# A change to a kernel

A Trainium2 kernel in raw Bass. Each change is traced through the code before it is run; then its result is given, and at the end why.

## The inputs

From the reference program:

~~~python
D_MODEL = 1024
BATCH = 1
SEQ = 512
DEPTH = 1
DEC_BATCH = 8
DEC_SEQ = 4
PAST_LEN = 2048
PAGE_SIZE = 128
D_MIX = D_MODEL
NSA_WIDTH = D_MIX // 2
GM_WIDTH = D_MIX - NSA_WIDTH
HEAD_DIM = 64
N_HEADS = NSA_WIDTH // HEAD_DIM
N_KV = 2
HPG = N_HEADS // N_KV
KV_WIDTH = N_KV * HEAD_DIM
L_BLK = 64
N_SEL = 16
WINDOW = 512
WIN_QBLK = 128
SEL_QBLK = 16
CMP_HIDDEN = 2 * HEAD_DIM
GM_DIM = 64
GM_GROUPS = GM_WIDTH // GM_DIM
CHUNK = 128
N_EGROUPS = 4
EXPERTS_PER_GROUP = 4
N_EXPERTS = N_EGROUPS * EXPERTS_PER_GROUP
TOP_K = 2
EXPERT_HIDDEN = 512
N_PROJ = NSA_WIDTH + 6 * KV_WIDTH + 3 * N_HEADS + 2 * GM_WIDTH
EPS = 1e-6
NEG_INF = -1e30
kernel_name = 'hymba_gmlp_nsa_hmoe_step'
~~~

The reference program's inputs, by name, type and shape:

~~~text
x_prompt: float32 [1, 512, 1024]
x_sample: float32 [8, 4, 1024]
cache_cmp_kv: float32 [1, 160, 128, 2, 2, 64]
cache_sel_kv: float32 [1, 160, 128, 2, 2, 64]
state_win_kv: float32 [1, 8, 512, 2, 2, 64]
page_table: int32 [8, 16]
norm1_g: float32 [1, 1024]
w_in: float32 [1, 1024, 2328]
pe_cmp: float32 [1, 2, 64, 64]
w_cmp1: float32 [1, 2, 4096, 128]
w_cmp2: float32 [1, 2, 128, 64]
gm_ln_g: float32 [1, 8, 64]
gm_ln_b: float32 [1, 8, 64]
w_spatial: float32 [1, 8, 128, 128]
b_spatial: float32 [1, 8, 128]
out_norm_g: float32 [1, 1024]
w_out: float32 [1, 1024, 1024]
norm2_g: float32 [1, 1024]
w_router_group: float32 [1, 1024, 4]
b_router_group: float32 [1, 4]
w_router_expert: float32 [1, 1024, 16]
b_router_expert: float32 [1, 16]
w_gate_e: float32 [1, 16, 1024, 512]
w_up_e: float32 [1, 16, 1024, 512]
w_down_e: float32 [1, 16, 512, 1024]
final_norm_g: float32 [1024]
~~~

## The kernel

This version passes the check below. Parts that the changes do not touch are left out, as marked.

~~~python
from contextlib import ExitStack
import numpy as np
import concourse.bass as bass
from concourse import mybir
F32 = mybir.dt.float32
I32 = mybir.dt.int32
U32 = mybir.dt.uint32
ALU = mybir.AluOpType
ACT = mybir.ActivationFunctionType
AX = mybir.AxisListType.X
P = 128
D = 1024
KD = D // P
SEQ = 512
NB, NT = 8, 4
NS = NB * NT
TOK = SEQ + NS
# ... lines 18 to 20 left out
H, HD, G, HPG = 8, 64, 2, 4
# ... lines 22 to 24 left out
PBLK = SEQ // L
# ... lines 26 to 29 left out
GM = 8
CUT = [(0, 512), (512, 1024), (1024, 1304), (1816, 2328), (1304, 1816)]
BLK_Q, BLK_KC, BLK_KW, BLK_V, BLK_U = range(5)
WIN_SLOT = (4, 5, 4, 5, 5)
WIN_AT = (0, 0, 1024, 0, 0)
WIN_LOADS = (0, 16, 16, 32, 48)
STATE_LOADS, WOUT_LOADS = (32, 64), (48, 80)
SEL_SLOT = (0, 1, 2, 3)
STATE_SLOT = (4, 5)
NPROJ = 2328
E, EH = 16, 512
FE = EH // P
# ... lines 42 to 59 stand in the diff
SLOT = 4096
CURW = NS
SELW = PAST + CURW
WINW = WIN + CURW
C_ID, C_ONE, C_TRI, C_IE = 0, 128, 256, 384
C_SX = C_IE + E
C_HS = C_SX + E - FIXED
C_SG = C_HS + P
C_SO = C_SG + 256
# ... lines 69 to 83 left out
def slopes():
    return np.exp2(-np.arange(1, H + 1, dtype=np.float64))
def constants():
    c = np.zeros((P, C_ND), np.float32)
    p = np.arange(P)
    c[:, C_ID:C_ID + P] = np.eye(P)
# ... lines 90 to 104 left out
    for i in range(PT):
        for hh in range(H):
            at = i * 64 + hh * PBLK
            dist = (i * P + p)[:, None] - ((np.arange(PBLK) + 1) * L - 1)[None, :]
            c[:, C_PB + at:C_PB + at + PBLK] = np.where(dist >= 0, slopes()[hh] * dist, BIG)
            c[:, C_PM + at:C_PM + at + PBLK] = dist >= 0
    now = PAST + t
    c[:, C_SB:C_SB + BLKS] = slope[:, None] * (now[:, None] - ((np.arange(BLKS) + 1) * L - 1))
    c[p, C_VM + p % 64 // PBLK] = 1
    q = np.arange(NS)
    c[:NS, C_WS:C_WS + NS] = (q[:, None] // NT == q // NT) & (q[:, None] <= q)
    c[:, C_IE:C_IE + E] = np.arange(E)
    for hh in range(H):
        own = slice(64 * (hh // HPG), 64 * (hh // HPG) + 64)
        c[own, C_QF + hh % HPG] = slopes()[0] / slopes()[hh]
        c[own, C_QI + hh % HPG] = slopes()[hh] / slopes()[0]
        c[:, C_SL + hh] = slopes()[hh] / slopes()[0]
    c[:, C_OF:C_OF + L] = -slope[:, None] * np.arange(L)
    c[:, C_BL:C_BL + BLKS] = slope[:, None] * (now[:, None] - L * np.arange(BLKS))
    back = t[:, None] - (q % NT)[None, :]
    mine = (q // NT)[None, :] == b[:, None]
# ... lines 126 to 137 stand in the diff
    i = np.arange(BLKS)
    earlier = (i[None, :] < i[:, None]).astype(np.float32).reshape(1, -1)
    return c, alibi, np.repeat(earlier, P, 0)
def hybrid_layer(nc, t, o):
    scratch_h2 = nc.dram_tensor("h2_rows", (TOK, D), F32, kind="Internal").ap()
    scratch_x3 = nc.dram_tensor("x3_rows", (TOK + CAP, D), F32, kind="Internal").ap()
    with ExitStack() as ctx:
# ... lines 145 to 147 left out
        def sem(name):
            if name not in sems:
                sems[name] = ctx.enter_context(nc.semaphore(name))
            return sems[name]
        ring = sb("ring", [P, 6, SLOT])
        xr = sb("xr", [P, 5120])
        qT = sb("qT", [P, HPG, TOK])
        ksT = sb("ksT", [P, TOK])
        kwT = sb("kwT", [P, TOK])
# ... lines 157 to 160 left out
        work = sb("work", [P, 3072])
# ... lines 162 to 176 left out
        slots = qbd[:, :, :].rearrange("p b n -> p (b n)")
        slot_tokens = slots[:, 0:PASSES * E].bitcast(I32)
        slot_w = slots[:, PASSES * E:2 * PASSES * E]
# ... lines 180 to 188 left out
        pb = [ps[:, i, :] for i in range(8)]
        ident = cst[:, C_ID:C_ID + P]
# ... lines 191 to 240 left out
        xe = [ugr[:, 1024 * k:1024 * (k + 1)] for k in range(2)]
        xeT = [vnr[:, 1024 * k:1024 * (k + 1)].rearrange("p (c n) -> p c n", c=KD) for k in range(2)]
        kvf = kvn[:, :, :].rearrange("p i n -> p (i n)")
        ye = [kvf[:, 1024 * k:1024 * (k + 1)] for k in range(2)]
        qf = qT[:, :, :].rearrange("p i n -> p (i n)")
        he = [qf[:, 512 * k:512 * (k + 1)].rearrange("p (f n) -> p f n", f=FE) for k in range(2)]
        sg = [qf[:, 1024 + 512 * k:1024 + 512 * (k + 1)].rearrange("p (f n) -> p f n", f=FE) for k in range(2)]
# ... lines 248 to 258 stand in the diff
        up_spare = (kvf[:, 0:SLOT // 2], cst[:, C_HS:C_HS + SLOT // 2])
        def up_weights(n):
            if n == 1:
                return [up_spare[k // 4][:, EH * (k % 4):EH * (k % 4) + EH] for k in range(KD)]
            whole = up_slots[n % 3] if n else ring[:, WU[0], :]
            return [whole[:, EH * k:EH * k + EH] for k in range(KD)]
        def whole_weights(slot):
            return [slot[:, EH * k:EH * k + EH] for k in range(KD)]
        found_rows = work[:, 0:E]
        heavier = work[:, 256:256 + (E - FIXED) ** 2].rearrange("p (e j) -> p e j", e=E - FIXED)
        placing = work[:, 512:512 + (E - FIXED) ** 2].rearrange("p (i e) -> p i e", e=E - FIXED)
        picked = work[:, 768:768 + (E - FIXED) ** 2].rearrange("p (i e) -> p i e", e=E - FIXED)
        count_key = work[:, 1024:1024 + E - FIXED]
        rank = work[:, 1040:1040 + E - FIXED]
        caps = vcp[:, 0:E]
        excess = work[:, 1072:1072 + E]
        in_place = work[:, 1088:1088 + E - FIXED]
# ... lines 276 to 278 left out
        expert_at = ints[:, 32:32 + E - FIXED]
# ... lines 280 to 286 left out
        token_row = work[:, 0:TOK]
        rows_of_last = cst[:, C_SL:C_SL + TOK]
        down_slots = ([ring[:, 0, D * f:D * f + D] for f in range(FE)], [ring[:, 1, D * f:D * f + D] for f in range(FE)],
                      [work[:, D:2 * D], work[:, 2 * D:3 * D], xr[:, SLOT:SLOT + D], cst[:, C_HS:C_HS + D]])
        DOWN_LOADS = (16, 16, 16 * FE)
        token_row_i = kwT[:, :].bitcast(I32)
        last_slot = kwT[:, 0:1]
        def adds_to(n):
            return min(n, E - 2) if n < E else n - 2
        def y_to(n):
            if n in (E - 2, E - 1):
                at = LIGHT_CAP * (E - 1 - n)
# ... lines 299 to 305 stand in the diff
        def is_split(n):
            return cap_of(n) < CAP
        def split_before(n):
            return sum(is_split(m) for m in range(n))
        def expert_units(b, first, eng, last, ahead=None):
            def unit(e, half, par):
# ... lines 312 to 363 left out
        def _(sp):
            def load(dst, src, name):
                sp.dma_start(dst, src).then_inc(sem(name), 16)
# ... lines 367 to 373 left out
            wv = ring[:, WIN_SLOT[BLK_Q], 0:KD * (b - a)].rearrange("p (k n) -> p k n", k=KD)
# ... lines 375 to 448 left out
            def slab(name, e):
                if isinstance(e, int):
                    return t[name][e]
                return t[name][bass.ds(e, 1), :, :].rearrange("o p n -> (o p) n")
# ... lines 453 to 479 left out
            for n in range(FIXED):
                load(ring[:, n, :], slab("w_down", n), "wd_in%d" % n)
# ... lines 482 to 484 left out
            for n in range(2):
                load(gf[n], t["gf"][:, W * n:W * n + W].to_broadcast([P, W]), "vectors_in")
# ... lines 487 to 491 left out
            def expert_of(n):
                return sp.value_load(expert_at[0:1, n - FIXED:n - FIXED + 1], min_val=0, max_val=E - 1)
            placed = {FIXED: expert_of(FIXED)}
            gate_in_turn(placed[2], 2)
# ... lines 496 to 498 left out
            up_in_turn(placed[2], 2)
            for n in range(FIXED + 1, E):
                placed[n] = expert_of(n)
                if n == FIXED + 1:
                    up_in_turn(placed[n], n)
            def down_in_turn(n):
                after(sp, "y_mm", 2 * n - 4)
                if n == E - 1:
                    for f in range(FE):
                        load(down_slots[n % 3][f], slab("w_down", placed[n])[:, D * f:D * f + D], "wd_last%d" % f)
                    return
# ... lines 510 to 525 stand in the diff
                if FIXED + 1 < n <= NEAR:
                    down_in_turn(n - 2)
                if NEAR <= n < E - 1:
                    down_in_turn(n - 1)
            down_in_turn(E - 1)
            sp.wait_ge(sem("flag_ready"), 1)
            more = sp.value_load(ints[0:1, 80:81], min_val=0, max_val=1)
            with sp.If(more != 0):
                with sp.Fori(1, PASSES) as b:
                    expert_units(b, gate_up, sp, down)
            sp.wait_ge(sem("y_all"), 1)
            for i in range(TILES):
                if i == PT:
                    sp.wait_ge(sem("y_mm"), 2 * E - 2)
                load(x2[0:ROWS[i], i, :], scratch_x3[i * P:i * P + ROWS[i], :], "x3_in%d" % min(i, 3))
# ... lines 541 to 550 left out
        def _(te):
            def mm(out, lhsT, rhs, start=True, stop=True):
                return nc.tensor.matmul(out, lhsT, rhs, start=start, stop=stop)
# ... lines 554 to 594 left out
            def project(n):
# ... lines 596 to 602 left out
                wv = ring[:, WIN_SLOT[nb], WIN_AT[nb]:WIN_AT[nb] + KD * (b - a)].rearrange("p (k n) -> p k n", k=KD)
# ... lines 604 to 654 left out
            def importance(hf):
# ... lines 656 to 658 left out
                nc.tensor.transpose(pb[STREAM][0:32, 0:128], small[:, 96:128], ident).then_inc(sem("imp_mm"), 1)
            def window_turned(hf):
# ... lines 661 to 665 left out
                nc.tensor.transpose(pb[SMALL][0:32, 0:128], pwin[:, WIN:WINW], ident).then_inc(sem("win_turned"), 1)
# ... lines 667 to 677 left out
            def selected_turned(hf, m):
# ... lines 679 to 684 left out
                if m == 3:
                    nc.tensor.transpose(pb[SMALL][0:32, 0:128], psel[:, PAST:SELW], ident).then_inc(sem("sel_turned"), 1)
            def sampled_values(hf):
# ... lines 688 to 694 left out
                for m in range(4):
                    for q, (r, b) in enumerate(lanes(hf)):
                        at = 1024 * q + 512 + 128 * m
# ... lines 698 to 723 left out
            def compressed_scores(c):
# ... lines 725 to 728 left out
                for k in range(2):
                    at = (2 * c + k) * P
# ... lines 731 to 734 left out
            def compressed_turned(c):
                te.wait_ge(sem("pcp_ready"), c + 1)
                nc.tensor.transpose(pb[7][:, 128:256], xc, ident).then_inc(sem("pct_mm"), 1)
# ... lines 738 to 744 left out
            def scores(s):
# ... lines 746 to 752 left out
                for h in hs:
                    for g in range(G):
                        at = (h - hs[0]) * n
                        ins = mm(pb[g][:, at:at + n], qT[rows_of(g), h, i * P:i * P + P], kt[rows_of(g), 0:n])
                ins.then_inc(sem("score_mm"), 1)
            def turn_probs(s):
# ... lines 759 to 766 left out
                for g in range(G):
                    for k in range(len(hs)):
                        for m in range(i + 1):
                            at = P * (m * len(hs) + k)
# ... lines 771 to 937 left out
            def weights_in_slots():
                for r in range(TILES):
                    rows = ROWS[ORDER[r]]
                    for k in range(2):
                        ins = mm(pb[7][0:CAP, 128:128 + E], in_slot[0:rows, r, k, 0:CAP],
                                 slot_of[0:rows, r, k, 1, :], r == 0 and k == 0, r == PT and k == 1)
                ins.then_inc(sem("slot_mm"), 1)
            def kept_warm(count):
                for _ in range(count):
                    mm(pb[5][:, 0:C_HS], ident, cst[:, 0:C_HS])
# ... lines 948 to 967 left out
            for hh in range(H):
                for hf in range(2):
                    at = C_SO + (hf * H + hh) * NS
# ... lines 971 to 1003 left out
            positions(3)
            kept_warm(2)
            router(4)
            tokens_in_slots(2)
            tokens_in_slots(3)
            kept_warm(2)
# ... lines 1010 to 1019 stand in the diff
                for k in range(KD):
                    ins = nc.tensor.transpose(pb[k // 4][:, P * (k % 4):P * (k % 4) + cap],
                                              xe[par][0:cap, P * k:P * k + P], ident[0:cap, 0:cap])
                ins.then_inc(sem("xt_mm"), 1)
            def up_in(n):
                if n == 0:
                    te.wait_ge(sem("wu_in1"), 16)
                elif n == 1:
                    te.wait_ge(sem("spare_in"), 32)
                else:
                    te.wait_ge(sem("wu_in%d" % (n % 3)), 16 * (n // 3 + (n % 3 > 0)))
            def gate_up(e, n, par, turn, light_done=None, cap=CAP, in_turn=False):
                te.wait_ge(sem("xt_ready"), 2 * n + 2)
                if light_done is None:
                    after(te, "h_ready", n)
                else:
                    te.wait_ge(sem("hl_ready"), light_done)
                for bank, done in ((2, "g_mm"), (3, "u_mm")):
                    if bank == 3:
                        if in_turn:
                            up_in(n)
                            wv = up_weights(n)
                        else:
                            te.wait_ge(sem("wu_in%d" % par), 16 * (turn - E // 2 + len(range(par, E, 3)) + (par > 0)))
                            wv = whole_weights(ring[:, WU[par], :])
                    elif in_turn:
                        te.wait_ge(sem("wg_in%d" % (n % 3)), 16 * (n // 3 + 1))
                        wv = whole_weights(gate_slots[n % 3])
                    else:
                        te.wait_ge(sem("wg_in%d" % par), 16 * (turn - E // 2 + len(range(par, E, 3)) + 1))
                        wv = whole_weights(ring[:, WG[par], :])
                    for f in range(FE):
                        for k in range(KD):
                            ins = mm(pb[bank][:, CAP * f:CAP * f + cap], wv[k][:, P * f:P * f + P],
                                     xeT[par][:, k, 0:cap], k == 0, k == KD - 1)
                    ins.then_inc(sem(done), 1)
            def down(e, n, par, turn, cap=CAP, in_turn=False):
                te.wait_ge(sem("h_ready"), n + 1)
                if in_turn:
                    te.wait_ge(sem("wd_in%d" % (n % 3)), DOWN_LOADS[n % 3] * (n // 3 + 1))
                    wv = down_slots[n % 3]
                else:
                    te.wait_ge(sem("wd_in%d" % par), 16 * (turn - E // 2 + len(range(par, E - 1, 3)) + 1))
                    wv = down_slots[par]
                after(te, "y_out0", n - 1)
                after(te, "y_out1", n - 1)
                for c in range(2):
                    for f in range(FE):
                        ins = mm(pb[4 + 2 * par + c][0:cap, :], he[par][:, f, 0:cap], wv[f][:, W * c:W * c + W], f == 0, f == FE - 1)
# ... lines 1069 to 1077 stand in the diff
                        te.wait_ge(sem("wg_in%d" % (n % 3)), 16 * (n // 3 + 1))
# ... lines 1079 to 1085 stand in the diff
                            ins = mm(pb[bank][64 * q:64 * q + 64, 0:256], xeT[n % 2][:, k, 0:LIGHT_CAP],
                                     wv[:, k, 256 * q:256 * q + 256], k == 0, k == KD - 1)
# ... lines 1088 to 1095 stand in the diff
            def light_down(n):
# ... lines 1097 to 1104 stand in the diff
                        te.wait_ge(sem("wd_last%d" % f), 16)
                    q, c = divmod(f, 2)
                    for d in range(2):
                        ins = mm(pb[4 + 2 * (n % 2)][64 * d:64 * d + 64, :], hT_light[:, P * c + 64 * q:P * c + 64 * q + LIGHT_CAP],
                                 wv[f][:, W * d:W * d + W], f == 0, f == FE - 1)
                        if f == FE - 1:
                            ins.then_inc(sem("y_mm"), 1)
            REST = MIDDLE_CAP - 64
            def middle_gate_up(n):
                te.wait_ge(sem("xt_ready"), 2 * n + 2)
                if is_split(n - 1):
                    te.wait_ge(sem("hl_ready"), split_before(n))
                else:
                    te.wait_ge(sem("h_ready"), n)
                for bank, done in ((2, "g_mm"), (3, "u_mm")):
                    if bank == 2:
                        te.wait_ge(sem("wg_in%d" % (n % 3)), 16 * (n // 3 + 1))
                        weights = gate_slots[n % 3]
                    else:
                        up_in(n)
                        weights = up_slots[n % 3]
                    wv = weights.rearrange("p (k f) -> p k f", k=KD)
                    for k in range(KD):
                        for q in range(2):
                            mm(pb[bank][64 * q:64 * q + 64, 0:256], xeT[n % 2][:, k, 0:64],
                               wv[:, k, 256 * q:256 * q + 256], k == 0, k == KD - 1)
                    for k in range(KD):
                        for q in range(4):
                            ins = mm(pb[bank][32 * q:32 * q + REST, 256:384], xeT[n % 2][:, k, 64:MIDDLE_CAP],
                                     wv[:, k, 128 * q:128 * q + 128], k == 0, k == KD - 1)
                    ins.then_inc(sem(done), 1)
            def middle_turned(n):
                te.wait_ge(sem("hl_ready"), split_before(n) + 1)
                te.wait_ge(sem("y_out0"), n - 1)
                te.wait_ge(sem("y_out1"), n - 1)
                for c in range(3):
                    ins = nc.tensor.transpose(pb[5 + 2 * (n % 2)][:, P * c:P * c + P], h_middle[:, P * c:P * c + P], ident)
                ins.then_inc(sem("hl_turned"), 1)
            def middle_down(n):
                te.wait_ge(sem("h_ready"), n + 1)
                te.wait_ge(sem("wd_in%d" % (n % 3)), DOWN_LOADS[n % 3] * (n // 3 + 1))
                wv = down_slots[n % 3]
                for f in range(FE):
                    q, c = divmod(f, 2)
                    for d in range(2):
                        ins = mm(pb[4 + 2 * (n % 2)][64 * d:64 * d + 64, :], hT_middle[:, P * c + 64 * q:P * c + 64 * q + 64],
                                 wv[f][:, W * d:W * d + W], f == 0, f == FE - 1)
                ins.then_inc(sem("y_mm"), 1)
                for f in range(FE):
                    for d in range(4):
# ... lines 1155 to 1171 stand in the diff
                else:
                    down(n, n, n % 2, n // 2, cap_of(n), True)
# ... lines 1174 to 1179 stand in the diff
            te.wait_ge(sem("flag_ready"), 1)
            for n in range(2, E - 1):
# ... lines 1182 to 1188 stand in the diff
            last_of(E - 2)
            first_of(E - 1)
            light_turned(E - 1)
            more = te.value_load(ints[0:1, 80:81], min_val=0, max_val=1)
            last_of(E - 1)
            def last_expert_spread(i, n):
                j = SUMMED[i][n] - 1
# ... lines 1196 to 1198 left out
                if i == PT:
                    te.wait_ge(sem("x3_summed"), SUMMED[0][n])
                    for q in (2 * n, 2 * n + 1):
                        ins = mm(bank[NS * (q % 2):NS * (q % 2) + NS, 0:256], rows_of_last[:, SEQ:TOK],
                                 y_last[:, 256 * q:256 * q + 256])
                elif i in (2, 3):
                    te.wait_ge(sem("x3_in%d" % i), 16 if i < 3 else 32)
                    mm(bank, ident, x2[:, i, W * n:W * n + W], True, False)
# ... lines 1207 to 1215 left out
            with te.Else():
                te.wait_ge(sem("y_out0"), E)
                te.wait_ge(sem("y_out1"), E)
                for b in range(1, PASSES):
# ... lines 1220 to 1222 left out
                te.wait_ge(sem("slots_ready"), 1 + 2 * PASSES)
                with te.Fori(1, PASSES) as b:
                    expert_units(b, gate_up, te, down, rows_turned)
                te.wait_ge(sem("y_out0"), PASSES * E)
                te.wait_ge(sem("y_out1"), PASSES * E)
                last_experts_spread()
        @block.scalar
        def _(act):
# ... lines 1231 to 1237 left out
            def compress(s):
                for c in range(2):
# ... lines 1240 to 1245 left out
                    for b in range(2):
                        at = P * s + 64 * b
# ... lines 1248 to 1251 left out
            def samples_projected(nb, n, bank):
# ... lines 1253 to 1257 left out
                for j in range(4):
                    r = slice(NS * j, NS * j + NS)
                    if nb >= BLK_V:
                        ins = A((vn, ug)[nb - BLK_V][0:NS, PT, P * j:P * j + P], bank[r, 0:P], ACT.Gelu_apprx_tanh,
                                scale=rtok[r, PT:TILES])
# ... lines 1263 to 1269 left out
                    else:
                        keys = min(70 * j + 70, 256) - 70 * j
                        ins = A(kvn[0:NS, PT, 256 + 70 * j:256 + 70 * j + keys], bank[r, 0:keys], ACT.Copy,
                                scale=rtok[r, PT:TILES])
# ... lines 1274 to 1276 left out
            def projected(n):
# ... lines 1278 to 1283 left out
                elif nb >= BLK_V:
                    A((vn, ug)[nb - BLK_V][0:rows, i, :], bank[0:rows, :], ACT.Gelu_apprx_tanh, scale=rtok[0:rows, i:i + 1]).then_inc(sem("proj_out"), 1)
# ... lines 1286 to 1293 left out
                elif nb == BLK_KC:
# ... lines 1295 to 1297 left out
                    A(kvn[0:rows, i, 0:256], bank[0:rows, 256:512], ACT.Copy, scale=rtok[0:rows, i:i + 1]).then_inc(sem("proj_out"), 1)
                else:
                    A(kvn[0:rows, i, 256:512], bank[0:rows, 0:256], ACT.Copy, scale=rtok[0:rows, i:i + 1])
                    A(gates[0:rows, i, :], bank[0:rows, 256:280], ACT.Copy, scale=rtok[0:rows, i:i + 1]).then_inc(sem("proj_out"), 1)
# ... lines 1302 to 1339 left out
            def compressed_exp(c):
                act.wait_ge(sem("pcx_ready"), c + 1)
                A(xc, xc, ACT.Exp, scale=-1.0).then_inc(sem("pce_ready"), 1)
# ... lines 1343 to 1387 left out
            A(gates[:, :, :], gates[:, :, :], ACT.Exp, scale=-1.0).then_inc(sem("gate_exp"), 1)
# ... lines 1389 to 1425 left out
            def mixed(r):
# ... lines 1427 to 1430 left out
                for k in range(KD):
                    A(mixT[r % 2][:, k, 0:rows], pb[k // 4][:, P * (k % 4):P * (k % 4) + rows],
                      ACT.Copy, scale=vec[:, KD + k:KD + k + 1]).then_inc(sem("mixT_ready"), 1)
# ... lines 1434 to 1499 left out
            def rows_out(n):
                par = n % 2
                act.wait_ge(sem("xt_mm"), n + 1)
                after(act, "u_mm", n - 1)
                cap = cap_of(n)
                nc.scalar.copy(xeT[par][:, 0:4, 0:cap], pb[0][:, :].rearrange("p (k n) -> p k n", k=4)[:, :, 0:cap]
                               ).then_inc(sem("xt_ready"), 1)
            def silu(n):
                par = n % 2
# ... lines 1509 to 1514 stand in the diff
                if cap == MIDDLE_CAP:
                    A(sg_middle, pb[2][:, 0:384], ACT.Silu).then_inc(sem("silu"), 1)
                    return
                A(sg[par][:, :, 0:cap], pb[2][:, :].rearrange("p (f n) -> p f n", f=FE)[:, :, 0:cap], ACT.Silu).then_inc(sem("silu"), 1)
            def y_out(n):
                act.wait_ge(sem("y_mm"), 2 * n + 1)
                if n not in (E - 2, E - 1):
# ... lines 1522 to 1527 stand in the diff
                    for d in range(2):
                        ins = A(ye[par][64:MIDDLE_CAP, 256 * d:256 * d + 256], pb[5 + 2 * par][32 * d:32 * d + MIDDLE_CAP - 64, 0:256],
                                ACT.Copy, scale=slot_w_rest[32 * d:32 * d + MIDDLE_CAP - 64, n:n + 1])
                    ins.then_inc(sem("y_out0"), 1)
                    return
                A(y_to(n)[:, 0:512], pb[4 + 2 * par][0:cap, :], ACT.Copy, scale=slot_w[0:cap, n:n + 1]).then_inc(sem("y_out0"), 1)
            def experts(b):
                rows_out(E * b)
                for n in range(E * b, E * b + E - 1):
                    silu(n)
                    rows_out(n + 1)
                    if n == 1:
                        act.wait_ge(sem("slots_ready"), 3)
# ... lines 1541 to 1543 left out
                silu(E * b + E - 1)
            experts(0)
            act.wait_ge(sem("flag_ready"), 1)
            more = act.value_load(ints[0:1, 80:81], min_val=0, max_val=1)
            y_out(E - 1)
            def squares_and_roots():
                A(small[:, 159:160], cst[:, C_ONE:C_ONE + 1], ACT.Sqrt)
                def square_and_root(i):
                    if i in (2, 3):
                        act.wait_ge(sem("spread_mm"), SUMMED[i][1])
                        A(ring[:, 2 + i // 4, D * (i % 4):D * (i % 4) + D].rearrange("p (n w) -> p n w", n=2),
                          ps[:, SUM_BANK[i]:SUM_BANK[i] + 2, :], ACT.Square,
                          accum_out=small[:, 2 * i:2 * i + 1]).then_inc(sem("x3_sq"), 1)
                    else:
                        act.wait_ge(sem("x3_summed"), SUMMED[i][1] if i < 2 else 6)
                        A(ring[0:ROWS[i], 2 + i // 4, D * (i % 4):D * (i % 4) + D], x2[0:ROWS[i], i, :], ACT.Square,
# ... lines 1560 to 1567 left out
            with act.Else():
                act.wait_ge(sem("slots_ready"), 1 + 2 * PASSES)
# ... lines 1570 to 1574 left out
        def _(dve):
            V = nc.vector
            chain = [0]
            def link(ins):
                chain[0] += 1
                ins.then_inc(sem("dve_step"), 1)
                dve.wait_ge(sem("dve_step"), chain[0])
# ... lines 1582 to 1776 left out
            def bias(s):
# ... lines 1778 to 1785 left out
                for h in hs:
                    for g in range(G):
                        at = (h - hs[0]) * n
# ... lines 1789 to 1821 left out
            def combine(pair):
# ... lines 1823 to 1826 left out
                at = 376 + 8 * (pair % 4)
# ... lines 1828 to 1997 left out
            def placed(r):
# ... lines 1999 to 2049 left out
            def tokens_from(found, dst, step):
                cap, cols = found.shape
# ... lines 2052 to 2054 left out
                V.scalar_tensor_tensor(out=dst, in0=nowhere[:, 0:cols], scalar=-1.0, in1=found,
                                       op0=ALU.add, op1=ALU.add).then_inc(sem("slots_ready"), 1)
            def token_table(b):
                dve.wait_ge(sem("slot_mm"), 2 * b + 1)
                tokens_from(pb[1][0:CAP, 0:E], slot_tokens[0:CAP, E * b:E * b + E], 2 * b + 1)
            def weight_table(b):
                dve.wait_ge(sem("slot_mm"), 2 * b + 2)
                V.tensor_copy(slot_w[0:CAP, E * b:E * b + E], pb[7][0:CAP, 128:128 + E]).then_inc(sem("slots_ready"), 1)
            def fixed_tokens():
                dve.wait_ge(sem("slot_mm"), 1)
                tokens_from(pb[1][0:CAP, 0:FIXED], slot_tokens[0:CAP, 0:FIXED], 1)
                link(V.tensor_copy(found_rows, pb[1][:, 0:E]))
            def experts_ranked():
                n = E - FIXED
                link(V.scalar_tensor_tensor(out=count_key, in0=cst[:, C_IE + FIXED:C_IE + E], scalar=-1.0 / 32,
                                            in1=counts[:, FIXED:E], op0=ALU.mult, op1=ALU.add))
                link(V.tensor_tensor(heavier, count_key[:, None, :].to_broadcast([P, n, n]),
                                     count_key[:, :, None].to_broadcast([P, n, n]), ALU.is_gt))
                link(V.tensor_reduce(rank, heavier, AX, ALU.add))
                link(V.tensor_tensor(placing, rank[:, None, :].to_broadcast([P, n, n]),
                                     cst[:, C_SX:C_SX + n][:, :, None].to_broadcast([P, n, n]), ALU.is_equal))
                link(V.tensor_tensor(picked, placing,
                                     cst[:, C_IE + FIXED:C_IE + E][:, None, :].to_broadcast([P, n, n]), ALU.mult))
                link(V.tensor_reduce(in_place, picked, AX, ALU.add))
                V.tensor_copy(expert_at, in_place).then_inc(sem("experts_placed"), 1)
            def in_order(table):
                n = E - FIXED
                link(V.tensor_tensor(picked, placing, table[:, None, FIXED:E].to_broadcast([P, n, n]), ALU.mult))
                link(V.tensor_reduce(in_place, picked, AX, ALU.add))
            def placed_tables():
                in_order(found_rows)
# ... lines 2086 to 2105 stand in the diff
                V.tensor_copy(ints[:, 80:81], top).then_inc(sem("flag_ready"), 1)
                dve.wait_ge(sem("flag_ready"), 1)
            fixed_tokens()
            dve.wait_ge(sem("rt_exp"), 2)
            link(V.tensor_reduce(gsum, ge, AX, ALU.add))
            link(V.reciprocal(gsum, gsum))
# ... lines 2112 to 2118 left out
            def rows_out(n):
                par = n % 2
                dve.wait_ge(sem("xt_mm"), n + 1)
                after(dve, "u_mm", n - 1)
                cap = cap_of(n)
                V.tensor_copy(xeT[par][:, 4:8, 0:cap], pb[1][:, :].rearrange("p (k n) -> p k n", k=4)[:, :, 0:cap]
                              ).then_inc(sem("xt_ready"), 1)
            def multiplied(n):
                par = n % 2
                dve.wait_ge(sem("u_mm"), n + 1)
                dve.wait_ge(sem("silu"), n + 1)
# ... lines 2130 to 2148 stand in the diff
                ins.then_inc(sem("h_ready"), 1)
            def y_out(n):
                dve.wait_ge(sem("y_mm"), 2 * n + 2)
                if n not in (E - 2, E - 1):
# ... lines 2153 to 2158 stand in the diff
                        ins = V.tensor_scalar(ye[par][64:MIDDLE_CAP, 256 * d:256 * d + 256],
                                              pb[5 + 2 * par][32 * d:32 * d + MIDDLE_CAP - 64, 0:256],
                                              slot_w_rest[32 * d:32 * d + MIDDLE_CAP - 64, n:n + 1], None, ALU.mult)
                    ins.then_inc(sem("y_out1"), 1)
                    return
                if cap == LIGHT_CAP:
                    V.tensor_scalar(y_to(n)[:, 512:1024], pb[4 + 2 * par][64:64 + LIGHT_CAP, :],
                                    slot_w_high[64:64 + LIGHT_CAP, n:n + 1], None, ALU.mult).then_inc(sem("y_out1"), 1)
                    return
                V.tensor_scalar(y_to(n)[:, 512:1024], pb[5 + 2 * par][0:cap, :], slot_w[0:cap, n:n + 1], None, ALU.mult
                                ).then_inc(sem("y_out1"), 1)
            def last_expert_rows():
# ... lines 2171 to 2173 left out
                V.tensor_copy(last_slot[0:LIGHT_CAP, :], slot_tokens[0:LIGHT_CAP, E - 1:E])
                link(V.tensor_copy(last_slot[LIGHT_CAP:2 * LIGHT_CAP, :], slot_tokens[0:LIGHT_CAP, E - 2:E - 1]))
                V.tensor_scalar(rows_of_last, token_row, last_slot, None, ALU.is_equal
                                ).then_inc(sem("last_rows"), 1)
                dve.wait_ge(sem("last_rows"), 2)
            def experts(b):
                rows_out(E * b)
# ... lines 2181 to 2190 stand in the diff
                        split_columns(n)
                    if n == 1:
                        last_expert_rows()
                y_out(E * b + E - 2)
                multiplied(E * b + E - 1)
                if b == 0:
                    split_columns(E - 1)
# ... lines 2198 to 2250 left out
            with dve.Else():
# ... lines 2252 to 2267 left out
                dve.wait_ge(sem("slots_ready"), 1 + 2 * PASSES)
# ... lines 2269 to 2273 left out
        def _(po):
# ... lines 2275 to 2319 left out
            nc.gpsimd.iota(slot_row_i, pattern=[[1, CAP]], base=1, channel_multiplier=0).then_inc(sem("iota"), 1)
            nc.gpsimd.iota(token_row_i, pattern=[[1, TOK]], base=0, channel_multiplier=0).then_inc(sem("iota"), 1)
# ... lines 2322 to 2339 left out
            po.dma_start(scratch_x3[TOK:TOK + CAP, :], xe[0][0:CAP, :]).then_inc(sem("x2_out"), 16)
# ... lines 2341 to 2344 left out
            po.wait_ge(sem("slots_ready"), 1)
            last_token = po.to_reg(TOK - 1)
            def gathered(n):
                after(po, "xt_mm", n - 1)
                if n == FIXED:
                    po.wait_ge(sem("slots_ready"), 2)
                cap = cap_of(n)
# ... lines 2352 to 2354 left out
            def added(n):
                po.wait_ge(sem("y_out0"), n + 1)
                po.wait_ge(sem("y_out1"), n + 1)
# ... lines 2358 to 2360 left out
                cap = cap_of(n)
                po.indirect_dma_start(scratch_x3, bass.IndirectOffsetOnAxis(slot_tokens[0:cap, n:n + 1].bitcast(U32), 0),
                                      ye[n % 2][0:cap, :], None, compute_op=ALU.add, bounds_check=last_token, oob_is_err=False).then_inc(sem("y_added"), 16)
# ... lines 2364 to 2375 left out
            po.wait_ge(sem("flag_ready"), 1)
# ... lines 2377 to 2381 left out
            with po.Else():
                po.wait_ge(sem("slots_ready"), 1 + 2 * PASSES)
                for b in range(1, PASSES):
                    experts(b)
                po.wait_ge(sem("y_added"), 16 * (E * PASSES - 2))
# ... lines 2387 to 2390 left out
def _layouts(inp):
# ... lines 2392 to 2400 left out
    return {
# ... lines 2402 to 2414 left out
        "ws_s": np.tile(ws[:, :NT, :NT].transpose(2, 0, 1), (NB, 1, NB)).reshape(NS, GM * NS),
# ... lines 2416 to 2442 left out
~~~

## The check

Each version is built for the chip and then run in the instruction-level simulator with its race detector on. The run must end, and the outputs must be finite and agree with the reference within bounds. A version can fail by a data race, a semaphore race, a deadlock, NaN or inf, wrong values, a read of memory that it has not written, or a refusal by the build. The simulator fills memory that was never written with NaN and refuses most reads of bytes that still belong to an earlier tile. The race detector takes semaphore waits and drains, with what follows from them, as order. Queue order serves between TensorE's matmuls and transposes, except in the row-tile case below; on another engine it does not order a compute instruction's write after an earlier compute instruction's read, whatever the distance. It also counts as data races, when nothing orders them, two engines on one PSUM bank and 32-partition quadrant, reads included; two matmuls from different row tiles of one tiling mode into one bank and quadrant; and two Pool instructions in which different Q7 cores both read or both write the same 16 partitions, the cores being counted from each operand's start partition. A wait on an engine's compute instruction covers its earlier compute instructions. Most reads of SBUF or PSUM bytes last written under another tensor's name are refused, padding included.

## Change 1, to the kernel above

~~~diff
--- before.py
+++ after.py
@@ -42,18 +42,18 @@
 CAP = 128
 MIDDLE_CAP = 96
 LIGHT_CAP = 64
+TINY_CAP = 32
 FIXED = 2
-HEAVY = (E - FIXED) // 2
-FULL_AT = (6, 8)
-FULL = len(FULL_AT)
-PASSES = 1 + -(-(TOK - LIGHT_CAP) // CAP)
+CAPS = (64, 128, 96, 32, 96, 64, 128, 64, 128, 64, 96, 64, 96, 96, 64, 64)
+FULL, HEAVY, PLAIN = (sum(c >= least for c in CAPS[FIXED:]) for least in (CAP, MIDDLE_CAP, LIGHT_CAP))
+PASSES = 1 + -(-(TOK - TINY_CAP) // CAP)
 EPS = 1e-6
+def cap_of(n):
+    return CAPS[n] if n < E else CAP
 def is_light(n):
-    return FIXED <= n < E - 3 and n % 2 == 1 or n in (E - 2, E - 1)
-def cap_of(n):
-    if n < FIXED or n in FULL_AT or n >= E:
-        return CAP
-    return LIGHT_CAP if is_light(n) else MIDDLE_CAP
+    return cap_of(n) == LIGHT_CAP
+def is_tiny(n):
+    return cap_of(n) == TINY_CAP
 BIG = 1e30
 FAR = 1 << 20
 HALF = NB // 2
@@ -126,12 +126,8 @@
     c[:, C_CU:C_CU + NS] = np.where(mine & (back >= 0), slope[:, None] * back, BIG)
     dist = now[:, None] - (PAST - WIN + np.arange(WIN))
     c[:, C_WB:C_WB + WIN] = np.where(dist <= WIN, slope[:, None] * dist, BIG)
-    at = np.arange(FIXED, E)
-    light = np.array([is_light(n) for n in at])
-    full = np.array([cap_of(n) == CAP for n in at])
-    middle = ~light & ~full
-    c[:, C_SX:C_SX + E - FIXED] = np.select([full, middle], [np.cumsum(full) - 1, FULL + np.cumsum(middle) - 1],
-                                            HEAVY + np.cumsum(light) - 1)
+    by_size = np.argsort([-n for n in CAPS[FIXED:]], kind="stable")
+    c[:, C_SX + by_size] = np.arange(E - FIXED)
     j = np.arange(SEQ)
     back = p[:, None] - (j[None, :] - (SEQ - P))
     alibi = np.stack([np.where(back >= 0, s * back, BIG) for s in slopes()], 1).astype(np.float32)
@@ -248,11 +244,13 @@
         hT_light = qf[:, 512:768]
         sg_light = qf[:, 1536:1792]
         h_light = qf[:, 1792:2048]
+        hT_tiny, sg_tiny, h_tiny = qf[:, 512:640], qf[:, 1536:1664], qf[:, 1792:1920]
         hT_middle = qf[:, 0:384]
         sg_middle = qf[:, 1024:1408]
         h_middle = kwT[:, 0:384]
         slot_w_high = slots[:, 2 * PASSES * E:2 * PASSES * E + E]
         slot_w_rest = slots[:, 2 * PASSES * E + E:2 * PASSES * E + 2 * E]
+        slot_w_low = slots[:, 2 * PASSES * E + 2 * E:2 * PASSES * E + 3 * E]
         WG, WU, WD = (2, 4), (3, 5), (0, 1)
         gate_slots = (ring[:, 2, :], ring[:, 4, :], xr[:, 0:SLOT])
         up_slots = (ring[:, 5, :], ring[:, 3, :], tabs[:, :])
@@ -299,7 +297,7 @@
                 return y_last[at:at + LIGHT_CAP, :]
             return ye[n % 2][0:cap_of(n), :]
         def same_kind(n):
-            return cap_of(n) == cap_of(n - 1)
+            return cap_of(n) == cap_of(n - 1) or {cap_of(n), cap_of(n - 1)} == {LIGHT_CAP, TINY_CAP}
         def after(eng, name, value):
             if not isinstance(value, int) or value > 0:
                 eng.wait_ge(sem(name), value)
@@ -510,16 +508,18 @@
                 if n % 3 < 2:
                     load(ring[:, n % 3, :], slab("w_down", placed[n]), "wd_in%d" % (n % 3))
                     return
-                if n == FIXED:
-                    sp.wait_ge(sem("flag_ready"), 1)
-                    sp.wait_ge(sem("u_mm"), 2)
-                for f in range(FE):
+                for f in range(FE - 1 if n == FIXED else 0, FE):
+                    if n == FIXED:
+                        sp.wait_ge(sem("u_mm"), 2)
                     load(down_slots[2][f], slab("w_down", placed[n])[:, D * f:D * f + D], "wd_in2")
             for n in range(FIXED + 1, E):
                 if n == E - 1:
                     down_in_turn(n - 1)
                 if n == FIXED + 2:
                     up_in_turn(placed[n], n)
+                    sp.wait_ge(sem("flag_ready"), 1)
+                    for f in range(FE - 1):
+                        load(down_slots[2][f], slab("w_down", placed[FIXED])[:, D * f:D * f + D], "wd_in2")
                 gate_in_turn(placed[n], n)
                 if n > FIXED + 2:
                     up_in_turn(placed[n], n)
@@ -1010,10 +1010,8 @@
             positions(4)
             kept_warm(1)
             tokens_in_slots(4)
-            kept_warm(3)
+            kept_warm(5)
             te.wait_ge(sem("weights_ready"), 1)
-            weights_in_slots()
-            kept_warm(1)
             def rows_turned(e, n, par, turn, cap=CAP):
                 te.wait_ge(sem("xe_in%d" % par), 16 * (turn + 1))
                 after(te, "xt_ready", 2 * n)
@@ -1069,9 +1067,9 @@
                     ins.then_inc(sem("y_mm"), 1)
             def light_gate_up(n):
                 te.wait_ge(sem("xt_ready"), 2 * n + 2)
-                if is_split(n - 1):
+                if n and is_split(n - 1):
                     te.wait_ge(sem("hl_ready"), split_before(n))
-                else:
+                elif n:
                     te.wait_ge(sem("h_ready"), n)
                 for bank, done in ((2, "g_mm"), (3, "u_mm")):
                     if bank == 2:
@@ -1079,7 +1077,7 @@
                         weights = gate_slots[n % 3]
                     else:
                         up_in(n)
-                        weights = up_slots[n % 3]
+                        weights = up_slots[n % 3 if n else 1]
                     wv = weights.rearrange("p (k f) -> p k f", k=KD)
                     for k in range(KD):
                         for q in range(2):
@@ -1088,8 +1086,8 @@
                     ins.then_inc(sem(done), 1)
             def light_turned(n):
                 te.wait_ge(sem("hl_ready"), split_before(n) + 1)
-                te.wait_ge(sem("y_out0"), n - 1)
-                te.wait_ge(sem("y_out1"), n - 1)
+                after(te, "y_out0", n - 1)
+                after(te, "y_out1", n - 1)
                 for c in range(2):
                     ins = nc.tensor.transpose(pb[5 + 2 * (n % 2)][:, P * c:P * c + P], h_light[:, P * c:P * c + P], ident)
                 ins.then_inc(sem("hl_turned"), 1)
@@ -1097,8 +1095,8 @@
                 te.wait_ge(sem("h_ready"), n + 1)
                 if n < E - 1:
                     te.wait_ge(sem("wd_in%d" % (n % 3)), DOWN_LOADS[n % 3] * (n // 3 + 1))
-                te.wait_ge(sem("y_out0"), n - 1)
-                te.wait_ge(sem("y_out1"), n - 1)
+                after(te, "y_out0", n - 1)
+                after(te, "y_out1", n - 1)
                 wv = down_slots[n % 3]
                 for f in range(FE):
                     if n == E - 1:
@@ -1155,17 +1153,55 @@
                         ins = mm(pb[5 + 2 * (n % 2)][32 * d:32 * d + REST, 0:256], hT_middle[:, 256 + 32 * f:256 + 32 * f + REST],
                                  wv[f][:, 256 * d:256 * d + 256], f == 0, f == FE - 1)
                 ins.then_inc(sem("y_mm"), 1)
+            def tiny_gate_up(n):
+                te.wait_ge(sem("xt_ready"), 2 * n + 2)
+                if is_split(n - 1):
+                    te.wait_ge(sem("hl_ready"), split_before(n))
+                else:
+                    te.wait_ge(sem("h_ready"), n)
+                for bank, done in ((2, "g_mm"), (3, "u_mm")):
+                    if bank == 2:
+                        te.wait_ge(sem("wg_in%d" % (n % 3)), 16 * (n // 3 + 1))
+                        weights = gate_slots[n % 3]
+                    else:
+                        up_in(n)
+                        weights = up_slots[n % 3]
+                    wv = weights.rearrange("p (k f) -> p k f", k=KD)
+                    for k in range(KD):
+                        for q in range(4):
+                            ins = mm(pb[bank][32 * q:32 * q + 32, 0:128], xeT[n % 2][:, k, 0:TINY_CAP],
+                                     wv[:, k, 128 * q:128 * q + 128], k == 0, k == KD - 1)
+                    ins.then_inc(sem(done), 1)
+            def tiny_turned(n):
+                te.wait_ge(sem("hl_ready"), split_before(n) + 1)
+                te.wait_ge(sem("y_out0"), n - 1)
+                te.wait_ge(sem("y_out1"), n - 1)
+                nc.tensor.transpose(pb[5 + 2 * (n % 2)][:, 0:P], h_tiny, ident).then_inc(sem("hl_turned"), 1)
+            def tiny_down(n):
+                te.wait_ge(sem("h_ready"), n + 1)
+                te.wait_ge(sem("wd_in%d" % (n % 3)), DOWN_LOADS[n % 3] * (n // 3 + 1))
+                wv = down_slots[n % 3]
+                for f in range(FE):
+                    for d in range(4):
+                        ins = mm(pb[4 + 2 * (n % 2)][32 * d:32 * d + TINY_CAP, 0:256], hT_tiny[:, 32 * f:32 * f + TINY_CAP],
+                                 wv[f][:, 256 * d:256 * d + 256], f == 0, f == FE - 1)
+                        if f == FE - 1 and d % 2:
+                            ins.then_inc(sem("y_mm"), 1)
             def turn_of(n):
                 rows_turned(n, n, n % 2, n // 2, cap_of(n))
             def first_of(n):
-                if is_light(n):
+                if is_tiny(n):
+                    tiny_gate_up(n)
+                elif is_light(n):
                     light_gate_up(n)
                 elif is_split(n):
                     middle_gate_up(n)
                 else:
                     gate_up(n, n, n % 2, n // 2, split_before(n) if n and is_split(n - 1) else None, cap_of(n), True)
             def last_of(n):
-                if is_light(n):
+                if is_tiny(n):
+                    tiny_down(n)
+                elif is_light(n):
                     light_down(n)
                 elif is_split(n):
                     middle_down(n)
@@ -1174,6 +1210,8 @@
             turn_of(0)
             first_of(0)
             turn_of(1)
+            weights_in_slots()
+            light_turned(0)
             first_of(1)
             turn_of(2)
             last_of(0)
@@ -1182,7 +1220,9 @@
                 first_of(n)
                 turn_of(n + 1)
                 last_of(n - 1)
-                if is_light(n):
+                if is_tiny(n):
+                    tiny_turned(n)
+                elif is_light(n):
                     light_turned(n)
                 elif is_split(n):
                     middle_turned(n)
@@ -1509,6 +1549,9 @@
                 act.wait_ge(sem("g_mm"), n + 1)
                 after(act, "h_ready", n - 1)
                 cap = cap_of(n)
+                if cap == TINY_CAP:
+                    A(sg_tiny, pb[2][:, 0:128], ACT.Silu).then_inc(sem("silu"), 1)
+                    return
                 if cap == LIGHT_CAP:
                     A(sg_light, pb[2][:, 0:256], ACT.Silu).then_inc(sem("silu"), 1)
                     return
@@ -1522,6 +1565,12 @@
                     after(act, "y_added", 16 * adds_to(n - 1))
                 cap = cap_of(n)
                 par = n % 2
+                if cap == TINY_CAP:
+                    for d in range(2):
+                        ins = A(ye[par][0:TINY_CAP, 256 * d:256 * d + 256], pb[4 + 2 * par][32 * d:32 * d + TINY_CAP, 0:256],
+                                ACT.Copy, scale=slot_w_low[32 * d:32 * d + TINY_CAP, n:n + 1])
+                    ins.then_inc(sem("y_out0"), 1)
+                    return
                 if cap == MIDDLE_CAP:
                     A(ye[par][0:64, 0:512], pb[4 + 2 * par][0:64, :], ACT.Copy, scale=slot_w[0:64, n:n + 1])
                     act.wait_ge(sem("y_mm"), 2 * n + 2)
@@ -2086,20 +2135,24 @@
                 link(V.tensor_scalar(nowhere[:, 0:E - FIXED], in_place, 0.0, empty_row, ALU.is_equal, ALU.mult))
                 V.scalar_tensor_tensor(out=slot_tokens[:, FIXED:E], in0=nowhere[:, 0:E - FIXED], scalar=-1.0, in1=in_place,
                                        op0=ALU.add, op1=ALU.add).then_inc(sem("slots_ready"), 1)
+            def placed_weights():
                 dve.wait_ge(sem("slot_mm"), 2)
                 in_order(pb[7][:, 128:128 + E])
                 link(V.tensor_copy(slot_w[:, 0:FIXED], pb[7][:, 128:128 + FIXED]))
                 link(V.tensor_copy(slot_w[:, FIXED:E], in_place))
                 for q in range(4):
                     V.tensor_copy(slot_w_rest[32 * q:32 * q + 32, :], slot_w[64:96, 0:E])
+                    V.tensor_copy(slot_w_low[32 * q:32 * q + 32, :], slot_w[0:32, 0:E])
                 V.tensor_copy(slot_w_high[64:128, :], slot_w[0:64, 0:E]).then_inc(sem("slots_ready"), 1)
             def overflow_flag():
                 top = rt[:, 511:512]
-                link(V.memset(caps[:, 0:FIXED], float(CAP)))
-                link(V.tensor_scalar(caps[:, FIXED:E], rank, HEAVY - 0.5, float(MIDDLE_CAP - LIGHT_CAP), ALU.is_lt, ALU.mult))
-                link(V.tensor_scalar(count_key, rank, FULL - 0.5, float(CAP - MIDDLE_CAP), ALU.is_lt, ALU.mult))
-                link(V.scalar_tensor_tensor(out=caps[:, FIXED:E], in0=caps[:, FIXED:E], scalar=float(LIGHT_CAP),
-                                            in1=count_key, op0=ALU.add, op1=ALU.add))
+                for n in range(FIXED):
+                    link(V.memset(caps[:, n:n + 1], float(CAPS[n])))
+                link(V.tensor_scalar(caps[:, FIXED:E], rank, PLAIN - 0.5, float(LIGHT_CAP - TINY_CAP), ALU.is_lt, ALU.mult))
+                for kinds, more_places in ((HEAVY, MIDDLE_CAP - LIGHT_CAP), (FULL, CAP - MIDDLE_CAP)):
+                    link(V.tensor_scalar(count_key, rank, kinds - 0.5, float(more_places), ALU.is_lt, ALU.mult))
+                    link(V.tensor_tensor(caps[:, FIXED:E], caps[:, FIXED:E], count_key, ALU.add))
+                link(V.tensor_scalar(caps[:, FIXED:E], caps[:, FIXED:E], float(TINY_CAP), None, ALU.add))
                 link(V.tensor_tensor(excess, counts, caps, ALU.subtract))
                 link(V.tensor_reduce(top, excess, AX, ALU.max))
                 link(V.tensor_scalar(top, top, 0.5, None, ALU.is_gt))
@@ -2130,19 +2183,23 @@
                 cap = cap_of(n)
                 if cap < CAP:
                     after(dve, "hl_turned", split_before(n if same_kind(n) else n - 1))
-                    if cap == LIGHT_CAP:
+                    if cap == TINY_CAP:
+                        ins = V.tensor_tensor(h_tiny, sg_tiny, pb[3][:, 0:128], ALU.mult)
+                    elif cap == LIGHT_CAP:
                         ins = V.tensor_tensor(h_light, sg_light, pb[3][:, 0:256], ALU.mult)
                     else:
                         ins = V.tensor_tensor(h_middle, sg_middle, pb[3][:, 0:384], ALU.mult)
                     ins.then_inc(sem("hl_ready"), 1)
                     return
-                after(dve, "y_mm", 2 * n - 2)
+                after(dve, "y_mm", 2 if n == 1 else 2 * n - 2)
                 V.tensor_tensor(he[par][:, :, 0:cap], sg[par][:, :, 0:cap], pb[3][:, :].rearrange("p (f n) -> p f n", f=FE)[:, :, 0:cap], ALU.mult
                                 ).then_inc(sem("h_ready"), 1)
             def split_columns(n):
                 dve.wait_ge(sem("hl_turned"), split_before(n) + 1)
                 dve.wait_ge(sem("y_mm"), 2 * n if same_kind(n) else 2 * n - 2)
-                if is_light(n):
+                if is_tiny(n):
+                    ins = V.tensor_copy(hT_tiny, pb[5 + 2 * (n % 2)][:, 0:128])
+                elif is_light(n):
                     ins = V.tensor_copy(hT_light, pb[5 + 2 * (n % 2)][:, 0:256])
                 else:
                     ins = V.tensor_copy(hT_middle, pb[5 + 2 * (n % 2)][:, 0:384])
@@ -2153,6 +2210,12 @@
                     after(dve, "y_added", 16 * adds_to(n - 1))
                 cap = cap_of(n)
                 par = n % 2
+                if cap == TINY_CAP:
+                    for d in (2, 3):
+                        ins = V.tensor_scalar(ye[par][0:TINY_CAP, 256 * d:256 * d + 256], pb[4 + 2 * par][32 * d:32 * d + TINY_CAP, 0:256],
+                                              slot_w_low[32 * d:32 * d + TINY_CAP, n:n + 1], None, ALU.mult)
+                    ins.then_inc(sem("y_out1"), 1)
+                    return
                 if cap == MIDDLE_CAP:
                     V.tensor_scalar(ye[par][0:64, 512:1024], pb[4 + 2 * par][64:128, :], slot_w_high[64:128, n:n + 1], None, ALU.mult)
                     for d in (2, 3):
@@ -2181,10 +2244,12 @@
                 if b == 0:
                     placed_tables()
                     overflow_flag()
-                    dve.wait_ge(sem("slots_ready"), 3)
                 for n in range(E * b, E * b + E - 1):
                     rows_out(n + 1)
                     multiplied(n)
+                    if n == 0:
+                        placed_weights()
+                        dve.wait_ge(sem("slots_ready"), 3)
                     if n > E * b:
                         y_out(n - 1)
                     if is_split(n):
~~~

### Trace

**Step 1. Hunks in order.**
- `CAPS` table; FULL, HEAVY, PLAIN, PASSES, `is_light`, `is_tiny`.
- `C_SX` is built by argsort.
- New views: `hT_tiny` qf[512:640], `sg_tiny` qf[1536:1664], `h_tiny` qf[1792:1920], `slot_w_low`.
- `same_kind` pairs 64 with 32.
- SP: three of the four `down_slots[2]` loads for expert 2 move to n == 4 behind `flag_ready`; only the fourth keeps `u_mm` 2.
- TE: `weights_in_slots` moves behind `turn_of(1)`; `kept_warm` counts change.
- TE: light functions accept n = 0, tiny functions are added, and `light_turned(0)` is added.
- ACT: tiny forms of silu and `y_out`.
- DVE: `placed_weights` is split from `placed_tables` and runs after `multiplied(0)`, hence after `overflow_flag`. `caps` is recomputed; tiny forms are added; `multiplied(1)` waits `y_mm` 2.

**Step 2. Counts.** CAPS[2:] is 96,32,96,64,128,64,128,64,96,64,96,96,64,64. FULL is 2, HEAVY is 7, PLAIN is 13. PASSES is 1 + 512/128 = 5, as before (1 + ceil(480/128) = 5). Only experts 0 (128 to 64) and 3 (64 to 32) change size. `by_size[r]` is the position of rank r, so `C_SX[position] = r`, which is what `placing` compares. The caps sums give 32, 32+32, +32, +32 = 128 for ranks 0 and 1, and 32 for rank 13. Both agree with the table.

**Step 3. Expert 0 as a light expert.** Gate weights are ring 2. Up weights are `up_slots[1]` = ring 3 = `WU[0]`, with `up_in(0)` on `wu_in1`. On DVE, `same_kind(0)` compares with `CAPS[-1]` = 64, so it is true; `split_before(0)` is 0 and no `hl_turned` wait arises. `multiplied(0)` makes `hl_ready` 1, and `light_turned(0)` waits for 1. `split_columns(0)` waits `hl_turned` 1 and `y_mm` 0, then fills qf[512:768].

Does `silu(1)`, writing qf[1536:2048], run over `h_light`? It waits `g_mm` 2, and those matmuls follow `light_turned(0)` in TE order and waited for `hl_ready` 1. That closes it. Does `multiplied(1)`, writing `he[1]` = qf[512:1024], run over `hT_light`? Its new wait `y_mm` 2 needs both increments of `light_down(0)`. Closed too.

**Step 4. Is there a cycle at the start?** TE runs turn 0, first 0, turn 1, weights, light_turned 0, first 1, turn 2, last 0. DVE runs rows 0, tables, flag, rows 1, multiplied 0, weights (`slot_mm` 2), split 0, rows 2, multiplied 1. `slot_mm` 2 is issued without needing anything DVE does after it. `light_down(0)` needs `h_ready` 1, given by `split_columns(0)` before `multiplied(1)`. No cycle is visible.

**Step 5. Bank 7.** `weights_in_slots` writes pb[7][:,128:144]; `placed_weights` reads it. The next TE writer of bank 7 is `down(1)`, which waits `h_ready` 2, made by `multiplied(1)` after those reads. Bank 5 takes `light_turned(0)`, and bank 4 `light_down(0)`. There is no collision here. Where `in_slot` and `slot_of` live is left out, so their longer life cannot be judged.

**Step 6. Expert 3, tiny.** `tiny_gate_up` writes [32, 128] into each quadrant of banks 2 and 3, after `hl_ready` 2. `h_tiny` is (q, token) by hidden; its transpose gives block f at columns 32f, as `tiny_down` reads. `y_mm` rises at d = 1 and d = 3, two increments. At the first, ACT reads quadrants 0 and 1 of bank 6 while TE may still write quadrants 2 and 3; the Trainium skill's PSUM page says different quadrants of one bank may be accessed together. DVE then reads quadrants 2 and 3. `multiplied(3)` waits `hl_turned` 1 and `split_columns(3)` waits `y_mm` 4, so `he[1]` has been read. `tiny_turned(3)` waits both `y_out` semaphores at 2, freeing banks 6 and 7.

**Step 7. Experts 4 and 5.** `multiplied(4)` waits `hl_turned` 2, the reader of the previous `h_middle`. `split_columns(4)` waits `y_mm` 6. For 5: `hl_turned` 3 and `y_mm` 8, covering the tiny readers. Expert 6 waits `y_mm` 10 before `he[0]`. The numbers hold.

**Step 8. `slot_w_low`.** It is columns 192 to 207 of `slots`; `qbd`'s size is left out. It is written after the linked `slot_w` copies and before the increment that makes `slots_ready` 3, which ACT awaits before its first `y_out`.

**Step 9. The moved SP loads against `work`.** `down_slots[2]` starts with `work[:, D:2*D]`, floats 1024 to 2047. `in_place = work[:, 1088:1088 + E - FIXED]` is floats 1088 to 1101, inside the first load's destination. What frees `work` for the load? The code says `sp.wait_ge(sem("flag_ready"), 1)`. Formerly the weights part was inside `placed_tables`, before `overflow_flag`, so `flag_ready` covered every use of `in_place`.

Now DVE does `placed_tables()`, `overflow_flag()` (flag 1), `rows_out(1)`, `multiplied(0)`, `placed_weights()`. The last calls `in_order(pb[7][:, 128:128 + E])`, whose `tensor_reduce(in_place, picked, ...)` writes floats 1088 to 1101, and `tensor_copy(slot_w[:, FIXED:E], in_place)` reads them. All this comes after the increment SP waits for.

**Step 10. Could another SP wait order them?** Before the three loads, SP passes `up_in_turn(placed[4], 4)`, whose body is left out. Its slot is ring 3, last read by expert 0's up matmuls, so the need is `u_mm` 1; that comes before `turn_of(1)` and `weights_in_slots` on TE. Even `u_mm` 2 would not help: `gate_up(1)` waits only `xt_ready` 4, `hl_ready` 1 and weight loads, all reachable before `placed_weights` on DVE. The gate loads before this point need at most expert 0's or expert 1's matmuls. `down_in_turn(2)` with `u_mm` 2 comes after, and covers only f = 3. Nothing printed waits for `slots_ready` 3 on SP.

In the other direction, DVE waits `slot_mm` 2 and its own chain, never `wd_in2`. So the DMA write and the DVE write and read of the same bytes are unordered. `picked` at 768 to 963 lies below 1024 and is safe.

**Step 11. Weighing.** The arithmetic and the new tiny route look consistent. The forecast failure is the unordered pair on `work[:, 1088:1102]`: the expert-2 down-weight DMA against `placed_weights`. It is open on every run, since no semaphore joins them. Wrong slot weights or down weights could follow, but the race detector should report the race first.

Verdict before the run: it fails with a data race (chance of passing: 4 in 100).

### Result

The version failed with a data race.

~~~text
RaceCondition: Single-core race (core 0)
WRITE(work) without proper synchronization with prior op WRITE(work) that updates wd_in2 to 16, but this WRITE only waited on wd_in2 >= 0. The prior op is SDMA packets on HWDGE queue of SP (qSPDynamicHW) engines 0,1,2,3,4,5,6,7,8,9,10,11,12,13,14,15 (#209 on engine 0).
Prior Instruction I-2218 :  SP DMACopy wait:S[flag_ready]>=1 out=[dt.float32@work_set+1024:[[3072, 128], [1, 1024]], R64[SP_bcreg0_lo:SP_bcreg0_hi]] in=[dt.float32@in_w_down_dram_set:R[SP_tmp_2080][[4096, 128], [1, 1024]], R64[SP_bcreg0_lo:SP_bcreg0_hi]] queue=qSPDynamicHW mode=Copy oob_is_err=True cce_op=AluOpType.bypass single_packet=False ant_dge_precooked=True  update:S[wd_in2]+=16
Current Instruction I-9503 : DVE TensorReduce wait:S[dve_step]>=296 out=[dt.float32@work_set+1088:[[3072, 128], [1, 14]]] in=[dt.float32@work_set+768:[[3072, 128], [14, 14], [1, 14]]] op=AluOpType.add axis=AxisListType.X  update:S[dve_step]++1
~~~

## Trying a fix

Step 9 already found this: I-2218 is SP's load of `work` from float 1024, held only by `flag_ready`. I-9503 is the `tensor_reduce` into `in_place` at float 1088, called by `placed_weights`. The weights need a destination outside `down_slots[2]`; their final home, `slot_w`, serves.

~~~diff
--- before.py
+++ after.py
@@ -2127,8 +2127,8 @@
                 link(V.tensor_reduce(in_place, picked, AX, ALU.add))
                 V.tensor_copy(expert_at, in_place).then_inc(sem("experts_placed"), 1)
-            def in_order(table):
+            def in_order(table, dst=in_place):
                 n = E - FIXED
                 link(V.tensor_tensor(picked, placing, table[:, None, FIXED:E].to_broadcast([P, n, n]), ALU.mult))
-                link(V.tensor_reduce(in_place, picked, AX, ALU.add))
+                link(V.tensor_reduce(dst, picked, AX, ALU.add))
             def placed_tables():
                 in_order(found_rows)
@@ -2138,7 +2138,6 @@
             def placed_weights():
                 dve.wait_ge(sem("slot_mm"), 2)
-                in_order(pb[7][:, 128:128 + E])
+                in_order(pb[7][:, 128:128 + E], slot_w[:, FIXED:E])
                 link(V.tensor_copy(slot_w[:, 0:FIXED], pb[7][:, 128:128 + FIXED]))
-                link(V.tensor_copy(slot_w[:, FIXED:E], in_place))
                 for q in range(4):
                     V.tensor_copy(slot_w_rest[32 * q:32 * q + 32, :], slot_w[64:96, 0:E])
~~~

After `flag_ready`, `placed_weights` touches `work` only in `placing` and `picked`, both below float 1024, so the early loads meet none of its accesses. The reduction is linked and fills the same `slot_w` columns as the removed copy. No count read elsewhere changes. The open risk is that the first race hid another, such as the later reads of `in_slot` and `slot_of`, whose places are left out. A pass is more likely than not. Chance of passing: 77 in 100.

The patched version passed the check.

The run confirms that the early loads and `placed_weights` no longer meet in `work`; it was not run on a chip. The patch cures the fault, adds no wait and keeps the three early loads. It gives up only a copy through `in_place`. "Held only by `flag_ready`" is true of I-2218's own wait; SP's earlier waits precede it too. The risk named for `in_slot` and `slot_of`, a guess at left-out lines, did not show.

## Why change 1 failed

A buffer that one engine reloads after a semaphore may not be used again by the engine that raised it, unless a further wait orders the two. This follows from the code and the message. Before the change, the weights part ran ahead of `overflow_flag()`, so `flag_ready` covered its use of `in_place` too.

The Trainium skill's big-picture page also calls unsynchronised access to one memory by independent engines a real hazard. On a chip, either wrong slot weights or damaged down weights could result, depending on timing (not run).

The trace in hindsight. The forecast was right. Step 9 decided it and step 10 excluded the printed waits; both hold. Recounted: FULL 2, HEAVY 7, PLAIN 13, PASSES 5, `slot_w_low` from column 192, `in_place` up to 1101.

Step 10 relied on the left-out bodies of `up_in_turn` and `gate_in_turn`. The message confirms that nothing in them ordered the pair. Step 5 left the life of `in_slot` and `slot_of` open, and step 8 the size of `qbd`; the patched version, which keeps their placement, settles both for the checker. It settles likewise that the start order in step 4 has no cycle.

To carry over. When work is moved past a semaphore increment on its own engine, list every other engine that waits on that increment. Check whether the moved lines still use bytes that the waiter then overwrites, or write bytes that it then reads, with no further wait that orders the two, aliases by column range included.
